# A change to a kernel

A Trainium2 kernel in Tile for eight cores. Each change is traced through the code before it is run; then its result is given, and at the end why.

## The inputs

From the reference program:

~~~python
D_MODEL = 1024
BATCH = 1
SEQ = 1024
DEPTH = 2
N_MIXERS = 2
N_GLA = (DEPTH + 1) // 2
N_DIFF = DEPTH // 2
GLA_HEADS = 4
GLA_DK = D_MODEL // 2
GLA_DV = D_MODEL
GLA_HK = GLA_DK // GLA_HEADS
GLA_HV = GLA_DV // GLA_HEADS
GLA_GATE_RANK = 16
GLA_TAU = 16.0
GLA_CHUNK = 64
DIFF_HEADS = 8
DIFF_HEAD_DIM = D_MODEL // (2 * DIFF_HEADS)
Q_BLOCK = 128
D_FF = -(-8 * D_MODEL // (3 * 256)) * 256
NORM_EPS = 1e-6
SUBLN_EPS = 1e-5
kernel_name = "hybrid_gla_diffattn_swiglu"
_drawn_inputs = setup_float32
def setup_float32(seed: int = 0) -> dict:
    key = jax.random.key(0)
    ks = jax.random.split(key, 20)
    D = D_MODEL
    def w(k, shape, fan_in):
        return jax.random.normal(k, shape, jnp.float32) * fan_in ** -0.5
    def gain(k, shape):
        return 1.0 + 0.02 * jax.random.normal(k, shape, jnp.float32)
    gla_in_w = 2 * GLA_DK + 2 * GLA_DV
    return {
        "x": jax.random.normal(ks[0], (BATCH, SEQ, D), jnp.float32),
        "gla_w_in": w(ks[1], (N_GLA, D, gla_in_w), D),
        "gla_w_gate_a": w(ks[2], (N_GLA, D, GLA_GATE_RANK), D),
        "gla_w_gate_b": w(ks[3], (N_GLA, GLA_GATE_RANK, GLA_DK), GLA_GATE_RANK),
        "gla_b_gate": 0.1 * jax.random.normal(ks[4], (N_GLA, GLA_DK), jnp.float32),
        "gla_norm": gain(ks[5], (N_GLA, GLA_HV)),
        "gla_w_out": w(ks[6], (N_GLA, GLA_DV, D), GLA_DV),
        "diff_w_in": w(ks[7], (N_DIFF, D, 3 * D), D),
        "diff_lam_q1": 0.1 * jax.random.normal(ks[8], (N_DIFF, DIFF_HEAD_DIM), jnp.float32),
        "diff_lam_k1": 0.1 * jax.random.normal(ks[9], (N_DIFF, DIFF_HEAD_DIM), jnp.float32),
        "diff_lam_q2": 0.1 * jax.random.normal(ks[10], (N_DIFF, DIFF_HEAD_DIM), jnp.float32),
        "diff_lam_k2": 0.1 * jax.random.normal(ks[11], (N_DIFF, DIFF_HEAD_DIM), jnp.float32),
        "diff_norm": gain(ks[12], (N_DIFF, 2 * DIFF_HEAD_DIM)),
        "diff_w_out": w(ks[13], (N_DIFF, D, D), D),
        "norm_mixer": gain(ks[14], (DEPTH, D)),
        "norm_ffn": gain(ks[15], (DEPTH, D)),
        "ffn_w_in": w(ks[16], (DEPTH, D, 2 * D_FF), D),
        "ffn_w_out": w(ks[17], (DEPTH, D_FF, D), D_FF),
        "norm_final": gain(ks[18], (D,)),
    }
def setup_float32(seed=0):
    import zlib
    import numpy as np
    out = dict(_drawn_inputs(seed))
    spreads = {}
    factors = {'gla_norm': 3.797,
     'diff_lam_k1': 8.0,
     'diff_lam_q2': 8.0,
     'diff_norm': 6.419,
     'norm_ffn': 2.761,
     'norm_final': 2.902}
    for name, (base, spread) in spreads.items():
        noise = np.random.default_rng([zlib.crc32(name.encode()), seed]).standard_normal(out[name].shape)
        drawn = base * np.exp(spread * noise) if base else spread * noise
        out[name] = __import__('jax').numpy.asarray(drawn.astype(out[name].dtype))
    for name, factor in factors.items():
        out[name] = (out[name] * factor).astype(out[name].dtype)
    return out
def setup_inputs():
    return {k: jnp.asarray(v).astype(jnp.bfloat16) for k, v in setup_float32(0).items()}
~~~

## The kernel

This version passes the check below.

~~~python
import math
import ml_dtypes
import numpy as np
from concourse import bass, mybir
from concourse.libnrt import ArmIdentity
from concourse.replica_groups import get_dma_mask_from_physical
BF = mybir.dt.bfloat16
F32 = mybir.dt.float32
ACT = mybir.ActivationFunctionType
ALU = mybir.AluOpType
AX = mybir.AxisListType
GROUPS = [list(range(8))]
LAMBDA_INIT = 0.8 - 0.6 * math.exp(-0.3)
F0 = 256
F1 = 96
def input_shard_spec():
    return {"x": (None, ("core_a", "core_b", "hbm"), None)}
def kernel(tc, ins, outs):
    nc = tc.nc
    out = outs[0]
    pid = nc.sync.partition_id()
    from contextlib import ExitStack
    with ExitStack() as ctx:
        cpool = ctx.enter_context(tc.sbuf_pool(name="consts", bufs=1))
        wpool = ctx.enter_context(tc.sbuf_pool(name="weights", bufs=1))
        apool = ctx.enter_context(tc.sbuf_pool(name="acts", bufs=1))
        ptp = ctx.enter_context(tc.psum_pool(name="ptp", bufs=1))
        ctx.enter_context(tc.manual_schedule(
                engines={mybir.EngineType.Pool, mybir.EngineType.PE, mybir.EngineType.DVE, mybir.EngineType.Activation}
            ))
        pstack = ctx.enter_context(ExitStack())
        mm = {}
        def psum_layout(**bufs):
            pstack.close()
            for nme, n in bufs.items():
                mm[nme] = pstack.enter_context(tc.psum_pool(name=f"ps_{nme}", bufs=n, reuse_waits="tile"))
        def bank(dt=F32, shape=None):
            return mm["bank"].tile(shape or [128, 512], dt, name="bank", tag="bank")
        psum_layout(bank=7)
        wsrc = cpool.tile([128, 512], BF, name="wsrc")
        nc.vector.memset(wsrc[:], 0.5)
        def warm(n):
            ps = bank()
            for i in range(n):
                nc.tensor.matmul(ps[:], lhsT=wsrc[:, 0:128], rhs=wsrc[:], start=(i == 0), stop=(i == n - 1))
        warm(7)
        eye = np.eye(128, dtype=np.float32)
        tri_ki = np.triu(np.ones((128, 128), np.float32))
        neg_qk = np.where(np.tril(np.ones((128, 128))) > 0, 0.0, -1e30).astype(np.float32)
        cstb_np = np.concatenate([eye, neg_qk, neg_qk.T, tri_ki], axis=1).astype(ml_dtypes.bfloat16)
        cstb_d = nc.inline_tensor(np.ascontiguousarray(cstb_np))
        cst_d = nc.inline_tensor(np.ascontiguousarray(eye))
        cstb = cpool.tile([128, 512], BF, name="cstb")
        nc.scalar.dma_start(out=cstb[:], in_=cstb_d[:, :])
        cst = cpool.tile([128, 128], F32, name="cst")
        ident_f = cst[:, 0:128]
        ident = cstb[:, 0:128]
        negqk = cstb[:, 128:256]
        negkq = cstb[:, 256:384]
        tri = cstb[:, 384:512]
        def sync_load(out, in_, gate=None):
            ld = nc.sync.dma_start(out=out, in_=in_)
            if gate is not None:
                tc.add_manual_dep(
                    ld.ins,
                    gate.ins.name,
                    mybir.DependencyInfo(mybir.DependencyClass.Sync, mybir.DependencyReason.DATA),
                    reason="weights queue behind the exchange",
                )
            return ld
        xraw = cpool.tile([128, 1024], BF, name="xraw")
        nc.sync.dma_start(out=xraw[:], in_=ins["x"][0])
        NM = 16
        vrow = cpool.tile([NM, 128], BF, name="vrow")
        nc.scalar.dma_start(out=vrow[:], in_=ins["norm_mixer"].rearrange("a (k p) -> (a k) p", p=128))
        NV = 20
        vrow2 = cpool.tile([NV, 128], BF, name="vrow2")
        head = pid // 2
        gw = ins["gla_w_in"][0].rearrange("(k p) c -> p k c", p=128)
        wvz = wpool.tile([128, 8, 144], BF, name="wvz")
        nc.sync.dma_start(out=wvz[:, :, 0:128], in_=gw[:, :, bass.ds(pid * 128 + 1024, 128)])
        nc.scalar.dma_start(
            out=wvz[:, :, 128:144],
            in_=ins["gla_w_gate_a"][0].rearrange("(k p) c -> p k c", p=128),
        )
        nc.scalar.dma_start(out=vrow2[0:16, :], in_=ins["norm_ffn"].rearrange("a (k p) -> (a k) p", p=128))
        nc.scalar.dma_start(out=vrow2[16:17, :], in_=ins["diff_norm"][:, :])
        nc.scalar.dma_start(out=vrow2[17:19, :], in_=ins["gla_norm"].rearrange("a (k p) -> (a k) p", p=128))
        nc.scalar.dma_start(out=cst[:], in_=cst_d[:, :])
        nc.sync.dma_start(out=vrow2[19:20, :], in_=ins["gla_b_gate"][:, bass.ds(head * 128, 128)])
        wb = wpool.tile([16, 128], BF, name="wb")
        nc.sync.dma_start(out=wb[:], in_=ins["gla_w_gate_b"][0][:, bass.ds(head * 128, 128)])
        wq = wpool.tile([128, 8, 128], BF, name="wq")
        wk = wpool.tile([128, 8, 128], BF, name="wk")
        wr = wpool.tile([128, 8, 128], BF, name="wr")
        wo_gla = wpool.tile([128, 8, 1024], BF, name="wo_gla", tag="womix")
        dw = ins["diff_w_in"][0].rearrange("(k p) c -> p k c", p=128)
        wdq = wpool.tile([128, 8, 128], BF, name="wdq")
        wdk = wpool.tile([128, 8, 128], BF, name="wdk")
        wdv = wpool.tile([128, 8, 128], BF, name="wdv")
        lam_in = cpool.tile([128, 4, 64], BF, name="lam_in")
        gfin = cpool.tile([128, 1024], BF, name="gfin")
        def load_ffn_in(layer, gate):
            w = ins["ffn_w_in"][layer].rearrange("(k p) c -> p k c", p=128)
            w0 = wpool.tile([128, 8, 2, F0], BF, name=f"fin0_{layer}", tag="fin0")
            w1 = wpool.tile([128, 8, 2, F1], BF, name=f"fin1_{layer}", tag="fin1")
            for u in range(2):
                sync_load(w0[:, :, u, :], w[:, :, bass.ds(pid * 352 + u * 2816, F0)], gate)
            for u in range(2):
                sync_load(w1[:, :, u, :], w[:, :, bass.ds(pid * 352 + u * 2816 + F0, F1)], gate)
            return w0, w1
        def load_ffn_out(layer, t, parts, gate):
            w = ins["ffn_w_out"][layer]
            for r in parts:
                if r < 8:
                    sync_load(
                        t[:, 2 * r : 2 * r + 2, :],
                        w[r * 352 : r * 352 + F0, :].rearrange("(t p) c -> p t c", p=128),
                        gate,
                    )
                    continue
                k = r - 8
                p = 0
                while p < 128:
                    flat = k * 128 + p
                    rr, c = divmod(flat, F1)
                    n = min(F1 - c, 128 - p)
                    row = rr * 352 + F0 + c
                    sync_load(t[p : p + n, 16 + k, :], w[row : row + n, :], gate)
                    p += n
        ones_f = cpool.tile([128, 128], F32, name="ones_f")
        nc.vector.memset(ones_f[:], 1.0)
        mhalf = cpool.tile([128, 8], F32, name="mhalf")
        nc.vector.memset(mhalf[:], -0.5)
        vcol = cpool.tile([128, NM + NV], F32, name="vcol")
        vps = ptp.tile([128, NM], BF, name="vps", tag="tp")
        nc.tensor.transpose(vps[:], vrow[:], ident[0:NM, 0:NM])
        nc.vector.tensor_copy(vcol[:, 0:NM], vps[:])
        dnorm = cpool.tile([128, 1], F32, name="dnorm")
        nbg = cpool.tile([128, 1], F32, name="nbg")
        def more_vectors():
            vps = ptp.tile([128, NV], BF, name="vps2", tag="tp")
            nc.tensor.transpose(vps[:], vrow2[:], ident[0:NV, 0:NV])
            nc.vector.tensor_copy(vcol[:, NM : NM + NV], vps[:])
            nc.vector.tensor_scalar(dnorm[:], vcol[:, 32:33], 1.0 - LAMBDA_INIT, None, ALU.mult)
            nc.vector.tensor_scalar(nbg[:], vcol[:, 35:36], -1.0, None, ALU.mult)
        def rsqrt(out_ap, in_ap, n, eps):
            nc.gpsimd.tensor_scalar(out_ap, in_ap, 1.0 / n, eps, ALU.mult, ALU.add)
            nc.gpsimd.tensor_tensor(out_ap, out_ap, mhalf[:, 0 : out_ap.shape[-1]], ALU.pow)
        class Gather:
            pass
        def norm_gather(idx, pieces, produce, finish, gcol, with_rows, mid=None):
            g = Gather()
            starts = [sum(pieces[:i]) for i in range(len(pieces))]
            where = {k0 + j: (i, j) for i, k0 in enumerate(starts) for j in range(pieces[i])}
            np_ = len(pieces)
            ss = apool.tile([128, np_], F32, name=f"ss{idx}", tag="ss")
            junk = apool.tile([128, 512], BF, name=f"sqj{idx}", tag="sqj")
            xt = apool.tile([128, 8 * 8 * 128], BF, name=f"xt{idx}", tag="xt")
            dests = [
                xt[:, k0 * 1024 : (k0 + n) * 1024].rearrange("p (r k t) -> p r k t", r=8, k=n)
                for k0, n in zip(starts, pieces)
            ]
            npay = 129 if with_rows else 1
            pay = apool.tile([128, npay], F32, name=f"pay{idx}", tag="pay")
            pall = apool.tile([128, 8, npay], F32, name=f"pall{idx}", tag="pall")
            with tc.collective(
                replica_groups=GROUPS, shared_outs=[xt[:], pall[:]], sems=np_ + 1
            ) as cc:
                produce(0, 0)
                produce(0, 1)
                for h, (k0, n) in enumerate(zip(starts, pieces)):
                    if h + 1 < np_:
                        produce(h + 1, 0)
                    xb, after = finish(h)
                    tp = ptp.tile([128, n, 128], BF, name=f"tp{idx}_{h}", tag="tp")
                    for kk in range(n):
                        nc.tensor.transpose(tp[:, kk, :], xb[:, kk * 128 : kk * 128 + 128], ident)
                    if h + 1 < np_:
                        produce(h + 1, 1)
                    nc.scalar.activation(junk[:, 0 : n * 128], xb, ACT.Square, accum_out=ss[:, h : h + 1])
                    mine = apool.tile([128, n, 128], BF, name=f"mine{idx}_{h}", tag=f"mine{h}")
                    c = gcol + k0
                    nc.vector.tensor_tensor(
                        mine[:],
                        tp[:],
                        vcol[:, c : c + n].rearrange("p (n o) -> p n o", o=1).broadcast_to([128, n, 128]),
                        ALU.mult,
                    )
                    inc = cc.remote_dma_broadcast_einops(
                        dests[h].rearrange("p r k t -> p r (k t)"),
                        mine[:].rearrange("p k t -> p (k t)"),
                        remote_sem=cc.sems[h],
                        repeat="R p f -> S p R f",
                    )
                    cc.wait_inc(cc.sems[h], inc, acquire=[dests[h]])
                    after()
                g.piece_trigger = cc.last_trigger
                g.ks = [list(range(k0, k0 + n)) for k0, n in zip(starts, pieces)]
                g.tok = lambda k, t: dests[where[k][0]][:, t, where[k][1], :]
                g.mov = lambda k, hh: dests[where[k][0]][:, 4 * hh : 4 * hh + 4, where[k][1], :]
                if idx == 0:
                    warm(7)
                if mid is not None:
                    mid(g)
                tot = apool.tile([128, 1], F32, name=f"tot{idx}", tag="tot")
                nc.vector.reduce_sum(tot[:], ss[:], axis=AX.X)
                rcol = pay[:, npay - 1 : npay]
                rsqrt(rcol, tot[:], 1024, 1e-6)
                if with_rows:
                    diag = apool.tile([128, 128], F32, name=f"diag{idx}", tag="diag")
                    nc.vector.tensor_scalar(diag[:], ident_f, rcol, None, ALU.mult)
                    rp = ptp.tile([128, 128], F32, name=f"rp{idx}", tag="tp")
                    nc.tensor.matmul(rp[:], lhsT=ones_f[:], rhs=diag[:], start=True, stop=True)
                    nc.vector.tensor_copy(pay[:, 0:128], rp[:])
                inc = cc.remote_dma_broadcast_einops(
                    pall[:], pay[:], remote_sem=cc.sems[np_], repeat="R p f -> S p R f"
                )
                cc.wait_inc(cc.sems[np_], inc, acquire=[pall[:]])
            g.trigger = cc.last_trigger
            g.pall = pall
            g.rcol = lambda t: pall[:, t, npay - 1 : npay]
            g.rows = lambda a, b: pall[:, a:b, 0:128]
            return g
        gstack = ExitStack()
        gpool = gstack.enter_context(tc.sbuf_pool(name="gla", bufs=1))
        vzp = [bank(shape=[128, 3, 144]) for _ in range(3)]
        def vz_part(h0, piece):
            for t in range(8):
                for k in h0.ks[piece]:
                    nc.tensor.matmul(
                        vzp[t // 3][:, t % 3, :],
                        lhsT=h0.tok(k, t),
                        rhs=wvz[:, k, :],
                        start=(k == 0 and t % 3 == 0),
                        stop=(k == 7 and t in (2, 5, 7)),
                    )
        rmask = gpool.tile([128, 8, 128], BF, name="rmask")
        Ko = gpool.tile([128, 8, 128], BF, name="Ko")
        A = gpool.tile([128, 8, 128], BF, name="A")
        h0 = norm_gather(
            0,
            [4, 4],
            lambda h, part: None,
            lambda h: (xraw[:, 512 * h : 512 * h + 512], lambda: None),
            0,
            True,
        )
        nc.gpsimd.memset(rmask[:], 1.0)
        nc.gpsimd.memset(rmask[:, :, 0:1], 0.0)
        nc.gpsimd.memset(Ko[:, :, 64:128], 0.0)
        nc.gpsimd.memset(A[:, :, 0:64], 0.0)
        sync_load(wk[:], gw[:, :, bass.ds(head * 128 + 512, 128)], h0.piece_trigger)
        sync_load(wq[:], gw[:, :, bass.ds(head * 128, 128)], h0.piece_trigger)
        sync_load(wr[:], gw[:, :, bass.ds(pid * 128 + 2048, 128)], h0.piece_trigger)
        for j in range(2):
            sync_load(
                wo_gla[:, 4 * j : 4 * j + 4, :],
                ins["gla_w_out"][0][j * 512 : j * 512 + 512, :].rearrange("(k p) c -> p k c", p=128),
                h0.trigger,
            )
        fin = load_ffn_in(0, h0.trigger)
        fout = wpool.tile([128, 22, 1024], BF, name="fout_0", tag="fout")
        load_ffn_out(0, fout, range(0, 3), h0.trigger)
        def fview(t):
            return t[:].rearrange("p c l -> p (c l)")
        def pair(t, c0):
            return t[:, c0 : c0 + 4, :]
        S16 = 1.0 / 16.0
        BIG = 1e38
        vz = gpool.tile([128, 8, 144], BF, name="vz")
        zT = gpool.tile([16, 1024], BF, name="zT")
        u = gpool.tile([128, 8, 128], F32, name="u", tag="g1")
        C = gpool.tile([128, 8, 128], F32, name="C", tag="g3")
        qs = gpool.tile([128, 8, 128], BF, name="qs")
        ks = gpool.tile([128, 8, 128], BF, name="ks")
        sr = gpool.tile([128, 8, 128], BF, name="sr")
        def project(w, hh):
            ps = bank()
            for k in range(8):
                nc.tensor.matmul(ps[:], lhsT=w[:, k, :], rhs=h0.mov(k, hh), start=(k == 0), stop=(k == 7))
            return ps
        def scaled(dst, ps, hh, scalar):
            nc.vector.scalar_tensor_tensor(
                dst[:, 4 * hh : 4 * hh + 4, :],
                ps[:].rearrange("p (c l) -> p c l", l=128),
                scalar,
                h0.rows(4 * hh, 4 * hh + 4),
                ALU.mult,
                ALU.mult,
            )
        vz_part(h0, 0)
        more_vectors()
        vz_part(h0, 1)
        for t in range(8):
            nc.scalar.activation(vz[:, t, :], vzp[t // 3][:, t % 3, :], ACT.Copy, scale=h0.rcol(t))
        kp = project(wk, 0)
        zps = ptp.tile([16, 8, 128], BF, name="zps", tag="tp")
        for t in range(8):
            nc.tensor.transpose(zps[:, t, :], vz[:, t, 128:144], ident)
        nc.vector.tensor_copy(zT[:], zps[:].rearrange("p a b -> p (a b)"))
        scaled(ks, kp, 0, 1.0)
        kp = project(wk, 1)
        ups = []
        for hh in range(2):
            ps = bank()
            nc.tensor.matmul(ps[:], lhsT=wb[:], rhs=zT[:, hh * 512 : hh * 512 + 512], start=True, stop=True)
            nc.scalar.activation(
                fview(u)[:, hh * 512 : hh * 512 + 512], ps[:], ACT.Softplus, scale=-1.0, bias=nbg[:]
            )
        scaled(ks, kp, 1, 1.0)
        for hh in range(2):
            hs = slice(hh * 512, hh * 512 + 512)
            nc.vector.tensor_tensor_scan(
                fview(C)[:, hs], fview(rmask)[:, hs], fview(u)[:, hs], 0.0, ALU.mult, ALU.add
            )
            if hh == 0:
                scaled(qs, project(wq, 0), 0, 128**-0.5)
        C4 = C[:].rearrange("p c (b l) -> p c b l", b=2)
        dE = gpool.tile([128, 8, 128], F32, name="dE", tag="g1")
        nc.gpsimd.tensor_tensor(dE[:], C[:], C[:, :, 127:128].broadcast_to([128, 8, 128]), ALU.subtract)
        Do = gpool.tile([128, 8, 64], F32, name="Do")
        nc.gpsimd.tensor_tensor(
            Do[:], C4[:, :, 0, :], C4[:, :, 1, 31:32].broadcast_to([128, 8, 64]), ALU.subtract
        )
        D = gpool.tile([128, 8, 2, 64], F32, name="D", tag="g2")
        for b in range(2):
            nc.vector.tensor_tensor(
                D[:, :, b, :], C4[:, :, b, :], C4[:, :, b, 31:32].broadcast_to([128, 8, 64]), ALU.subtract
            )
        scaled(qs, project(wq, 1), 1, 128**-0.5)
        Eq = gpool.tile([128, 8, 128], BF, name="Eq")
        nc.scalar.activation(fview(Eq), fview(C), ACT.Exp, scale=-S16)
        Dv = D[:].rearrange("p c b l -> p (c b l)")
        Ed = gpool.tile([128, 8, 128], BF, name="Ed")
        nc.scalar.activation(fview(Ed), Dv, ACT.Exp, scale=-S16)
        Ekd = gpool.tile([128, 8, 128], BF, name="Ekd")
        nc.scalar.activation(fview(Ekd), Dv, ACT.Exp, scale=S16)
        Ek = gpool.tile([128, 8, 128], BF, name="Ek")
        nc.scalar.activation(fview(Ek), fview(dE), ACT.Exp, scale=S16)
        Eo = gpool.tile([128, 8, 64], BF, name="Eo")
        nc.scalar.activation(Eo[:], Do[:], ACT.Exp, scale=S16)
        dec = gpool.tile([128, 8, 1], F32, name="dec")
        nc.scalar.activation(dec[:], C[:, :, 127:128], ACT.Exp, scale=-S16)
        Qe = gpool.tile([128, 8, 128], BF, name="Qe")
        nc.gpsimd.tensor_tensor(fview(Qe), fview(Eq), fview(qs), ALU.mult)
        Qd = gpool.tile([128, 8, 128], BF, name="Qd")
        nc.vector.scalar_tensor_tensor(fview(Qd), fview(Ed), BIG, fview(qs), ALU.min, ALU.mult)
        Kd = gpool.tile([128, 8, 128], BF, name="Kd")
        nc.vector.scalar_tensor_tensor(fview(Kd), fview(Ekd), BIG, fview(ks), ALU.min, ALU.mult)
        Ke = gpool.tile([128, 8, 128], BF, name="Ke")
        nc.vector.tensor_tensor(fview(Ke), fview(Ek), fview(ks), ALU.mult)
        nc.vector.tensor_tensor(Ko[:, :, 0:64], Eo[:], ks[:, :, 0:64], ALU.mult)
        rps = []
        for c0 in range(0, 8, 4):
            ps = bank(shape=[128, 4, 128])
            for j in range(4):
                for k in range(8):
                    nc.tensor.matmul(
                        ps[:, j, :], lhsT=h0.tok(k, c0 + j), rhs=wr[:, k, :], start=(k == 0), stop=(k == 7)
                    )
            rps.append(ps)
        pds, pos = [], []
        for c0 in range(0, 8, 4):
            pd = bank(shape=[128, 4, 128])
            for j in range(4):
                c = c0 + j
                nc.tensor.matmul(pd[:, j, :], lhsT=Kd[:, c, :], rhs=Qd[:, c, :], start=True, stop=True)
            pds.append(pd)
        ktp = ptp.tile([128, 8, 128], BF, name="ktp", tag="tp")
        for c in range(7):
            nc.tensor.transpose(ktp[:, c, :], Ke[:, c, :], ident)
        KeT = gpool.tile([128, 8, 128], BF, name="KeT")
        nc.scalar.activation(KeT[:, 0:7, :], ktp[:, 0:7, :], ACT.Copy)
        for n, c0 in enumerate(range(0, 8, 4)):
            for b in range(2):
                sl = slice(64 * b, 64 * b + 64)
                nc.vector.tensor_tensor(
                    A[sl, c0 : c0 + 4, sl],
                    pds[n][sl, :, sl],
                    tri[sl, sl].rearrange("p (o l) -> p o l", o=1).broadcast_to([64, 4, 64]),
                    ALU.mult,
                )
        for c0 in range(0, 8, 4):
            po = bank(shape=[128, 4, 64])
            for j in range(4):
                c = c0 + j
                nc.tensor.matmul(po[:, j, :], lhsT=Ko[:, c, :], rhs=Qd[:, c, 64:128], start=True, stop=True)
            nc.scalar.activation(A[0:64, c0 : c0 + 4, 64:128], po[0:64, :, :], ACT.Copy)
        S = gpool.tile([128, 8, 128], F32, name="S", tag="g1")
        Sb = gpool.tile([128, 8, 128], BF, name="Sb")
        for c0 in range(0, 7, 4):
            kv = bank(shape=[128, 4, 128])
            for j in range(min(4, 7 - c0)):
                c = c0 + j
                nc.tensor.matmul(kv[:, j, :], lhsT=KeT[:, c, :], rhs=vz[:, c, 0:128], start=True, stop=True)
            for j in range(min(4, 7 - c0)):
                c = c0 + j
                if c == 0:
                    nc.vector.tensor_copy(S[:, 1, :], kv[:, j, :])
                else:
                    nc.vector.scalar_tensor_tensor(
                        S[:, c + 1, :], S[:, c, :], dec[:, c, :], kv[:, j, :], ALU.mult, ALU.add
                    )
                nc.gpsimd.tensor_copy(Sb[:, c + 1, :], S[:, c + 1, :])
        for n, c0 in enumerate(range(0, 8, 4)):
            for j in range(4):
                nc.scalar.activation(sr[:, c0 + j, :], rps[n][:, j, :], ACT.Silu, scale=h0.rcol(c0 + j))
        og = gpool.tile([128, 8, 128], BF, name="og")
        sq = gpool.tile([128, 128], BF, name="sq")
        ssg = gpool.tile([128, 8, 1], F32, name="ssg")
        for c0 in range(0, 8, 4):
            po = bank(shape=[128, 4, 128])
            for j in range(4):
                c = c0 + j
                nc.tensor.matmul(po[:, j, :], lhsT=A[:, c, :], rhs=vz[:, c, 0:128], start=True, stop=(c == 0))
                if c:
                    nc.tensor.matmul(po[:, j, :], lhsT=Qe[:, c, :], rhs=Sb[:, c, :], start=False, stop=True)
            nc.vector.tensor_tensor(pair(og, c0), po[:], pair(sr, c0), ALU.mult)
            for j in range(4):
                nc.scalar.activation(sq[:], po[:, j, :], ACT.Square, accum_out=ssg[:, c0 + j, :])
        warm(18)
        oTm = apool.tile([128, 8, 128], BF, name="oTm", tag="oT")
        ssr = apool.tile([128, 8, 1], F32, name="ssr")
        with tc.collective(replica_groups=GROUPS, shared_outs=[oTm[:], ssr[:]], sems=2) as cc:
            inc = cc.remote_dma_broadcast_einops(
                oTm[:], og[:], remote_sem=cc.sems[0], rearrange="R p S f -> S p R f"
            )
            inc2 = cc.remote_dma_broadcast_einops(
                ssr[:], ssg[:], remote_sem=cc.sems[1], rearrange="R p S f -> S p R f"
            )
            cc.wait_inc(cc.sems[0], inc, acquire=[oTm[:]])
            cc.wait_inc(cc.sems[1], inc2, acquire=[ssr[:]])
        gstack.close()
        load_ffn_out(0, fout, range(3, 5), cc.last_trigger)
        rh = apool.tile([128, 4], F32, name="rh")
        nc.vector.tensor_tensor(rh[:], ssr[:, 0::2, 0], ssr[:, 1::2, 0], ALU.add)
        rsqrt(rh[:], rh[:], 256, 1e-6)
        dg = apool.tile([128, 4, 128], BF, name="dg")
        for hd in range(4):
            nc.vector.tensor_scalar(dg[:, hd, :], ident, rh[:, hd : hd + 1], None, ALU.mult)
        oT = [apool.tile([128, 4, 128], BF, name=f"oTg{j}") for j in range(2)]
        for j in range(2):
            ps = bank(shape=[128, 4, 128])
            for hd in range(4):
                nc.tensor.matmul(ps[:, hd, :], lhsT=oTm[:, 2 * hd + j, :], rhs=dg[:, hd, :], start=True, stop=True)
            if j == 0:
                nc.vector.tensor_scalar(oT[j][:], ps[:], vcol[:, 33 + j : 34 + j], None, ALU.mult)
            else:
                nc.scalar.activation(oT[j][:], ps[:], ACT.Copy, scale=vcol[:, 33 + j : 34 + j])
        x = cpool.tile([128, 1024], F32, name="xres")
        PC = [2, 2, 2, 2]
        PW = [256 * p for p in range(4)]
        xb = apool.tile([128, 1024], BF, name="xb")
        class Out:
            def __init__(self, prev):
                self.prev = prev
                self.acc = {}
            def bank(self, p):
                if p not in self.acc:
                    self.acc[p] = bank(shape=[128, 256])
                return self.acc[p]
            def finish(self, p, want_b=True):
                sl = slice(PW[p], PW[p] + 256)
                def after():
                    nc.vector.tensor_tensor(x[:, sl], self.acc[p][:], self.prev[:, sl], ALU.add)
                if want_b:
                    nc.vector.tensor_tensor(xb[:, sl], self.acc[p][:], self.prev[:, sl], ALU.add)
                return xb[:, sl], after
        class GlaOut(Out):
            def produce(self, p, part):
                for r in range(4 * part, 4 * part + 4):
                    nc.tensor.matmul(
                        self.bank(p)[:],
                        lhsT=oT[r % 2][:, r // 2, :],
                        rhs=wo_gla[:, r, PW[p] : PW[p] + 256],
                        start=(r == 0),
                        stop=(r == 7),
                    )
        def ffn(layer, hg, fin, fout, extra):
            w0, w1 = fin
            hid = [
                apool.tile([128, 8, F0], BF, name=f"hid0_{layer}", tag="hid0"),
                apool.tile([128, 8, F1], BF, name=f"hid1_{layer}", tag="hid1"),
            ]
            rec = [
                apool.tile([128, 8, F0], BF, name=f"rec0_{layer}", tag="rec0"),
                apool.tile([128, 8, F1], BF, name=f"rec1_{layer}", tag="rec1"),
            ]
            hT = {}
            flats = [rec[0][:].rearrange("p r f -> p (r f)"), rec[1][:].rearrange("p r f -> p (r f)")]
            def turn(gi):
                t0, t1 = ((0, 8), (8, 16), (16, 19), (19, 22))[gi]
                n = t1 - t0
                tp = bank(BF, shape=[128, 8, 128])
                dst = apool.tile([128, n, 128], BF, name=f"hT{layer}_{gi}", tag=f"hT{gi}")
                for j in range(n):
                    t = t0 + j
                    src = flats[0][:, t * 128 : t * 128 + 128] if t < 16 else flats[1][:, (t - 16) * 128 : (t - 15) * 128]
                    nc.tensor.transpose(tp[:, j, :], src, ident)
                    hT[t] = dst[:, j, :]
                if gi % 2 == 0:
                    nc.vector.tensor_copy(dst[:], tp[:, 0:n, :])
                else:
                    nc.scalar.activation(dst[:], tp[:, 0:n, :], ACT.Copy)
            for g, (w, F) in enumerate(((w0, F0), (w1, F1))):
                for ts in (range(5), range(5, 8)):
                    pss = {}
                    for ks_ in hg.ks:
                        for t in ts:
                            if ks_[0] == 0:
                                pss[t] = bank(shape=[128, 2, F])
                            for k in ks_:
                                nc.tensor.matmul(
                                    pss[t][:], lhsT=hg.tok(k, t), rhs=w[:, k], start=(k == 0), stop=(k == 7)
                                )
                    for t in ts:
                        sg = apool.tile([128, F], BF, name=f"sg{layer}_{g}_{t}", tag=f"sg{g}", bufs=3)
                        nc.scalar.activation(sg[:], pss[t][:, 0, :], ACT.Silu, scale=hg.rcol(t))
                        nc.vector.scalar_tensor_tensor(
                            hid[g][:, t, :], pss[t][:, 1, :], hg.rcol(t), sg[:], ALU.mult, ALU.mult
                        )
                    if g == 0 and ts[0] == 0:
                        extra()
                    if g == 1 and ts[0] == 0:
                        turn(0)
                        turn(1)
                with tc.collective(replica_groups=GROUPS, shared_outs=[rec[g][:]], sems=1) as cc:
                    inc = cc.remote_dma_broadcast_einops(
                        rec[g][:], hid[g][:], remote_sem=cc.sems[0], rearrange="R p S f -> S p R f"
                    )
                    cc.wait_inc(cc.sems[0], inc, acquire=[rec[g][:]])
            class FfnOut(Out):
                def mms(self, p, ts):
                    for t in ts:
                        nc.tensor.matmul(
                            self.bank(p)[:],
                            lhsT=hT[t],
                            rhs=fout[:, t, PW[p] : PW[p] + 256],
                            start=(t == 0),
                            stop=(t == 21),
                        )
                def produce(self, p, part):
                    if p == 0 and part == 0:
                        self.mms(0, range(16))
                        self.mms(1, range(16))
                        turn(2)
                        turn(3)
                    lo = 16 if p < 2 else 0
                    if p > 0:
                        self.mms(p, range(lo, lo + 4) if part == 0 else range(lo + 4, 22))
                    elif part == 0:
                        self.mms(p, range(lo, 22))
            return FfnOut(x)
        go = GlaOut(xraw)
        h1 = norm_gather(1, PC, go.produce, go.finish, 16, False)
        dstack = ExitStack()
        dpool = dstack.enter_context(tc.sbuf_pool(name="diff", bufs=1, reuse_waits="tile"))
        qa = [dpool.tile([128, 1024], BF, name=f"qa{a}") for a in range(2)]
        ka = [dpool.tile([128, 1024], BF, name=f"ka{a}") for a in range(2)]
        MROW = (64, 0)
        vx = dpool.tile([128, 8, 129], BF, name="vx")
        mxp = [dpool.tile([128, 8, 128], BF, name=f"mxp{a}") for a in range(2)]
        def clear():
            for a in range(2):
                lo = slice(64, 128) if a == 0 else slice(0, 64)
                nc.vector.memset(qa[a][lo, :], 0.0)
                nc.vector.memset(ka[a][lo, :], 0.0)
                nc.vector.memset(ka[a][MROW[a] : MROW[a] + 1, :], -1.0)
                nc.vector.memset(mxp[a][:], 0.0)
            nc.vector.memset(vx[:, :, 128:129], 1.0)
        load_ffn_out(0, fout, range(5, 14), h1.trigger)
        sync_load(wdq[:], dw[:, :, bass.ds(pid * 128, 128)], h1.trigger)
        sync_load(wdk[:], dw[:, :, bass.ds(pid * 128 + 1024, 128)], h1.trigger)
        sync_load(wdv[:], dw[:, :, bass.ds(pid * 128 + 2048, 128)], h1.trigger)
        for i, nme in enumerate(["diff_lam_q1", "diff_lam_k1", "diff_lam_q2", "diff_lam_k2"]):
            sync_load(lam_in[:, i, :], ins[nme][:, :].broadcast_to([128, 64]), h1.trigger)
        sync_load(gfin[:], ins["norm_final"].rearrange("(o d) -> o d", o=1).broadcast_to([128, 1024]), h1.trigger)
        ff = ffn(0, h1, fin, fout, clear)
        tok4 = lambda ap: ap.rearrange("p (c l) -> p c l", l=128)
        kb = [bank() for _ in range(2)]
        qb = [bank() for _ in range(2)]
        def qk_part(h, piece):
            for w, bs, hh in ((wdk, kb, 0), (wdq, qb, 0), (wdk, kb, 1), (wdq, qb, 1)):
                for k in h.ks[piece]:
                    nc.tensor.matmul(bs[hh][:], lhsT=w[:, k, :], rhs=h.mov(k, hh), start=(k == 0), stop=(k == 7))
        def attn_mid(h):
            for piece in range(2):
                qk_part(h, piece)
        h2 = norm_gather(2, PC, ff.produce, ff.finish, 8, True, attn_mid)
        qk_part(h2, 2)
        qk_part(h2, 3)
        wo_diff = wpool.tile([128, 8, 1024], BF, name="wo_diff", tag="womix")
        for j in range(2):
            sync_load(
                wo_diff[:, 4 * j : 4 * j + 4, :],
                ins["diff_w_out"][0][j * 512 : j * 512 + 512, :].rearrange("(k p) c -> p k c", p=128),
                h2.trigger,
            )
        fin = load_ffn_in(1, h2.trigger)
        fout = wpool.tile([128, 22, 1024], BF, name="fout_1", tag="fout")
        load_ffn_out(1, fout, range(14), h2.trigger)
        lprod = cpool.tile([128, 2, 64], F32, name="lprod")
        nc.vector.tensor_tensor(lprod[:], lam_in[:, 0::2, :], lam_in[:, 1::2, :], ALU.mult)
        lsum = cpool.tile([128, 2], F32, name="lsum")
        nc.vector.reduce_sum(lsum[:], lprod[:], axis=AX.X)
        lexp = cpool.tile([128, 2], F32, name="lexp")
        nc.scalar.activation(lexp[:], lsum[:], ACT.Exp)
        neglam = cpool.tile([128, 1], F32, name="neglam")
        nc.vector.tensor_scalar(
            neglam[:], lexp[:, 1:2], lexp[:, 0:1], LAMBDA_INIT, ALU.subtract, ALU.subtract
        )
        def evac(hh):
            for dst, bs in ((ka, kb), (qa, qb)):
                for a in range(2):
                    pr = slice(64 * a, 64 * a + 64)
                    nc.vector.tensor_tensor(
                        tok4(dst[a][pr, hh * 512 : hh * 512 + 512]),
                        tok4(bs[hh][pr, :]),
                        h2.pall[pr, 4 * hh : 4 * hh + 4, 0:128],
                        ALU.mult,
                    )
        def best(i, a):
            ps = mm["wide"].tile([128, 8, 128], F32, name="wide", tag="wide")
            flat = ps[:].rearrange("p a b -> p (a b)")
            w = (i + 1) * 128
            for c0 in range(0, w, 512):
                c1 = min(w, c0 + 512)
                nc.tensor.matmul(
                    flat[:, c0:c1],
                    lhsT=qa[a][:, i * 128 : i * 128 + 128],
                    rhs=ka[a][:, c0:c1],
                    start=True,
                    stop=(c1 < w),
                )
            nc.tensor.matmul(ps[:, i, :], lhsT=ident, rhs=negqk, start=False, stop=True)
            nc.vector.reduce_max(mxp[a][:, i, MROW[a] : MROW[a] + 1], flat[:, 0:w], axis=AX.X)
        def rows(i):
            ps = ptp.tile([128, 2, 128], F32, name="mrow", tag="tp")
            for a in range(2):
                nc.tensor.matmul(ps[:, a, :], lhsT=mxp[a][:, i, :], rhs=ident, start=True, stop=True)
            for a in range(2):
                mr = MROW[a]
                nc.scalar.activation(qa[a][mr : mr + 1, i * 128 : i * 128 + 128], ps[mr : mr + 1, a, :], ACT.Copy)
        PT = [dpool.tile([128, 36 * 128], BF, name=f"PT{a}") for a in range(2)]
        offs = [i * (i + 1) // 2 * 128 for i in range(8)]
        def probs(i):
            for a in range(2):
                for j0 in range(0, i + 1, 4):
                    j1 = min(i + 1, j0 + 4)
                    ps = bank(shape=[128, 4, 128])
                    for j in range(j0, j1):
                        nc.tensor.matmul(
                            ps[:, j - j0, :],
                            lhsT=ka[a][:, j * 128 : j * 128 + 128],
                            rhs=qa[a][:, i * 128 : i * 128 + 128],
                            start=True,
                            stop=(j < i),
                        )
                    if j1 == i + 1:
                        nc.tensor.matmul(ps[:, i - j0, :], lhsT=ident, rhs=negkq, start=False, stop=True)
                    o = offs[i] + j0 * 128
                    w = (j1 - j0) * 128
                    nc.scalar.activation(
                        PT[a][:, o : o + w], ps[:, 0 : j1 - j0, :].rearrange("p a b -> p (a b)"), ACT.Exp, scale=0.125
                    )
        od = dpool.tile([128, 8, 128], F32, name="od")
        ORDER = [1, 3, 5, 7, 6, 4, 2, 0]
        GRP = ((0, 4), (4, 7), (7, 8))
        ssd = [dpool.tile([128, b - a], F32, name=f"ssd{a}") for a, b in GRP]
        rsd = dpool.tile([128, 8, 2], F32, name="rsd")
        odT = dpool.tile([128, 8, 128], BF, name="odT")
        sqd = dpool.tile([128, 128], F32, name="sqd")
        pos = {}
        def ssq(n):
            g = 0 if n < 4 else 1 if n < 7 else 2
            return ssd[g][:, n - GRP[g][0] : n - GRP[g][0] + 1]
        def values(n):
            i = ORDER[n]
            po = bank(shape=[128, 2, 129])
            for a in range(2):
                for j in range(i + 1):
                    o = offs[i] + j * 128
                    nc.tensor.matmul(
                        po[:, a, :], lhsT=PT[a][:, o : o + 128], rhs=vx[:, j, :], start=(j == 0), stop=(j == i)
                    )
            pos[n] = dpool.tile([128, 2, 129], F32, name=f"pos{n}", tag="pos", bufs=3)
            nc.scalar.activation(pos[n][:], po[:], ACT.Copy)
        def weigh(n):
            nc.vector.reciprocal(rsd[:, n, :], pos[n][:, :, 128])
            o1 = dpool.tile([128, 128], F32, name=f"o1_{n}", tag="o1", bufs=2)
            nc.gpsimd.tensor_scalar(o1[:], pos[n][:, 1, 0:128], rsd[:, n, 1:2], neglam[:], ALU.mult, ALU.mult)
            return o1
        def combine(n, o1):
            nc.vector.scalar_tensor_tensor(
                od[:, n, :], pos[n][:, 0, 0:128], rsd[:, n, 0:1], o1[:], ALU.mult, ALU.add
            )
            nc.vector.scalar_tensor_tensor(
                sqd[:], od[:, n, :], 1.0, od[:, n, :], ALU.mult, ALU.mult, accum_out=ssq(n)
            )
        def subroot(g):
            rsqrt(ssd[g][:], ssd[g][:], 128, 1e-5)
        def subnorm(g):
            lo, hi = GRP[g]
            idx = sorted(range(lo, hi), key=lambda n: ORDER[n])
            otp = ptp.tile([128, 4, 128], BF, name="otp", tag="tp")
            for m, n in enumerate(idx):
                ob = dpool.tile([128, 128], BF, name=f"ob{n}", tag="ob", bufs=3)
                nc.vector.tensor_scalar(ob[:], od[:, n, :], ssq(n), None, ALU.mult)
                nc.tensor.transpose(otp[:, m, :], ob[:], ident)
            b0, b1 = ORDER[idx[0]], ORDER[idx[-1]]
            nc.scalar.activation(odT[:, b0 : b1 + 1 : 2, :], otp[:, 0 : hi - lo, :], ACT.Copy, scale=dnorm[:])
        def project_v(c0):
            ps = bank(shape=[128, 4, 128])
            for j in range(4):
                for k in range(8):
                    nc.tensor.matmul(
                        ps[:, j, :], lhsT=h2.tok(k, c0 + j), rhs=wdv[:, k, :], start=(k == 0), stop=(k == 7)
                    )
            for j in range(4):
                nc.scalar.activation(vx[:, c0 + j, 0:128], ps[:, j, :], ACT.Copy, scale=h2.rcol(c0 + j))
        project_v(0)
        project_v(4)
        evac(0)
        evac(1)
        psum_layout(bank=3, wide=2)
        o1s = {}
        for n in range(13):
            if n < 8:
                best(ORDER[n], 0)
            if 2 <= n < 10:
                probs(ORDER[n - 2])
            if n < 8:
                best(ORDER[n], 1)
            if 1 <= n < 9:
                rows(ORDER[n - 1])
            if 3 <= n < 11:
                values(n - 3)
            if 4 <= n < 12:
                o1s[n - 4] = weigh(n - 4)
            if n >= 5:
                combine(n - 5, o1s.pop(n - 5))
            if n == 8:
                subroot(0)
            if n == 10:
                subnorm(0)
            if n == 11:
                subroot(1)
        subroot(2)
        subnorm(1)
        warm(4)
        subnorm(2)
        psum_layout(bank=7)
        warm(8)
        oT2 = apool.tile([128, 8, 128], BF, name="oT2", tag="oT")
        with tc.collective(replica_groups=GROUPS, shared_outs=[oT2[:]], sems=1) as cc:
            inc = cc.remote_dma_broadcast_einops(
                oT2[:], odT[:], remote_sem=cc.sems[0], rearrange="R p S f -> S p R f"
            )
            cc.wait_inc(cc.sems[0], inc, acquire=[oT2[:]])
        dstack.close()
        class DiffOut(Out):
            def produce(self, p, part):
                for r in range(4 * part, 4 * part + 4):
                    nc.tensor.matmul(
                        self.bank(p)[:],
                        lhsT=oT2[:, r, :],
                        rhs=wo_diff[:, r, PW[p] : PW[p] + 256],
                        start=(r == 0),
                        stop=(r == 7),
                    )
        do = DiffOut(x)
        h3 = norm_gather(3, PC, do.produce, do.finish, 24, False)
        ff = ffn(1, h3, fin, fout, lambda: None)
        fss = apool.tile([128, 4], F32, name="fss")
        fj = apool.tile([128, 512], BF, name="fj", tag="sqj")
        ypool = ctx.enter_context(tc.sbuf_pool(name="y", bufs=1, reuse_waits="tile"))
        xg = ypool.tile([128, 1024], F32, name="xg")
        y = [ypool.tile([128, 512], BF, name=f"y{h}") for h in range(2)]
        yall = [ypool.tile([128, 8, 512], BF, name=f"yall{h}") for h in range(2)]
        with tc.collective(replica_groups=GROUPS, shared_outs=[yall[0][:], yall[1][:]], sems=2) as cc:
            ff.produce(0, 0)
            for p in range(4):
                if p < 3:
                    ff.produce(p + 1, 0)
                    ff.produce(p + 1, 1)
                ff.finish(p, False)[1]()
                sl = slice(PW[p], PW[p] + 256)
                nc.scalar.activation(fj[:, 0:256], x[:, sl], ACT.Square, accum_out=fss[:, p : p + 1])
                nc.vector.tensor_tensor(xg[:, sl], x[:, sl], gfin[:, sl], ALU.mult)
            ftot = apool.tile([128, 1], F32, name="ftot")
            nc.vector.reduce_sum(ftot[:], fss[:], axis=AX.X)
            rsqrt(ftot[:], ftot[:], 1024, 1e-6)
            nc.vector.tensor_scalar(y[0][:], xg[:, 0:512], ftot[:], None, ALU.mult)
            nc.scalar.activation(y[1][:], xg[:, 512:1024], ACT.Copy, scale=ftot[:])
            phys = {a.logical: a.pa for a in (ArmIdentity(k, n=128) for k in range(128))}
            for arm in tc.SwitchCoreId(engines=[mybir.EngineType.Pool], n=128):
                rank = arm.logical % 8
                base = arm.logical - rank
                to = phys[base]
                for h in range(2):
                    cc.remote_dma(
                        yall[h][:, rank, :],
                        y[h][:],
                        remote_sem=cc.sems[h],
                        pid=to.pnc,
                        routing_id=arm.pa.rid,
                        dma_engine_mask=get_dma_mask_from_physical(arm.pa.phys, to.phys),
                    )
                if rank == 0:
                    for h in range(2):
                        inc = sum(
                            get_dma_mask_from_physical(phys[base + r].phys, to.phys).bit_count() for r in range(8)
                        )
                        cc.wait_inc(cc.sems[h], inc, acquire=[yall[h][:]])
        ov = out[0].rearrange("(r p) f -> p r f", p=128)
        with tc.If(pid == 0):
            for h in range(2):
                nc.sync.dma_start(out=ov[:, :, 512 * h : 512 * h + 512], in_=yall[h][:])
~~~

## The check

Each version is built for the chip and then run in the instruction-level simulator with its race detector on. The run must end, and the outputs must be finite and agree with the reference within bounds. A version can fail by a data race, a semaphore race, a deadlock, NaN or inf, wrong values, a read of memory that it has not written, or a refusal by the build. The simulator fills memory that was never written with NaN and refuses most reads of bytes that still belong to an earlier tile. Tile gives a tile its slot at its first write; tiles of one tag take their slots in the order in which the code first writes them, while other ready work may be reordered; a deadlock over slots is found when the kernel is built.

## Change 1, to the kernel above

~~~diff
--- before.py
+++ after.py
@@ -644,36 +644,33 @@
                 nc.scalar.activation(qa[a][mr : mr + 1, i * 128 : i * 128 + 128], ps[mr : mr + 1, a, :], ACT.Copy)
         PT = [dpool.tile([128, 36 * 128], BF, name=f"PT{a}") for a in range(2)]
         offs = [i * (i + 1) // 2 * 128 for i in range(8)]
-        def probs(i):
-            for a in range(2):
-                for j0 in range(0, i + 1, 4):
-                    j1 = min(i + 1, j0 + 4)
-                    ps = bank(shape=[128, 4, 128])
-                    for j in range(j0, j1):
-                        nc.tensor.matmul(
-                            ps[:, j - j0, :],
-                            lhsT=ka[a][:, j * 128 : j * 128 + 128],
-                            rhs=qa[a][:, i * 128 : i * 128 + 128],
-                            start=True,
-                            stop=(j < i),
-                        )
-                    if j1 == i + 1:
-                        nc.tensor.matmul(ps[:, i - j0, :], lhsT=ident, rhs=negkq, start=False, stop=True)
-                    o = offs[i] + j0 * 128
-                    w = (j1 - j0) * 128
-                    nc.scalar.activation(
-                        PT[a][:, o : o + w], ps[:, 0 : j1 - j0, :].rearrange("p a b -> p (a b)"), ACT.Exp, scale=0.125
-                    )
+        def prob(i, a, j0):
+            j1 = min(i + 1, j0 + 4)
+            ps = bank(shape=[128, 4, 128])
+            for j in range(j0, j1):
+                nc.tensor.matmul(
+                    ps[:, j - j0, :],
+                    lhsT=ka[a][:, j * 128 : j * 128 + 128],
+                    rhs=qa[a][:, i * 128 : i * 128 + 128],
+                    start=True,
+                    stop=(j < i),
+                )
+            if j1 == i + 1:
+                nc.tensor.matmul(ps[:, i - j0, :], lhsT=ident, rhs=negkq, start=False, stop=True)
+            o = offs[i] + j0 * 128
+            w = (j1 - j0) * 128
+            nc.scalar.activation(
+                PT[a][:, o : o + w], ps[:, 0 : j1 - j0, :].rearrange("p a b -> p (a b)"), ACT.Exp, scale=0.125
+            )
         od = dpool.tile([128, 8, 128], F32, name="od")
         ORDER = [1, 3, 5, 7, 6, 4, 2, 0]
-        GRP = ((0, 4), (4, 7), (7, 8))
+        GRP = ((0, 4), (4, 8))
         ssd = [dpool.tile([128, b - a], F32, name=f"ssd{a}") for a, b in GRP]
         rsd = dpool.tile([128, 8, 2], F32, name="rsd")
         odT = dpool.tile([128, 8, 128], BF, name="odT")
-        sqd = dpool.tile([128, 128], F32, name="sqd")
         pos = {}
         def ssq(n):
-            g = 0 if n < 4 else 1 if n < 7 else 2
+            g = n // 4
             return ssd[g][:, n - GRP[g][0] : n - GRP[g][0] + 1]
         def values(n):
             i = ORDER[n]
@@ -684,17 +681,24 @@
                     nc.tensor.matmul(
                         po[:, a, :], lhsT=PT[a][:, o : o + 128], rhs=vx[:, j, :], start=(j == 0), stop=(j == i)
                     )
-            pos[n] = dpool.tile([128, 2, 129], F32, name=f"pos{n}", tag="pos", bufs=3)
-            nc.scalar.activation(pos[n][:], po[:], ACT.Copy)
+            if n < 5:
+                pos[n] = dpool.tile([128, 2, 129], F32, name=f"pos{n}", tag="pos", bufs=3)
+                nc.scalar.activation(pos[n][:], po[:], ACT.Copy)
+            else:
+                pos[n] = po
+        def recip(n):
+            nc.vector.reciprocal(rsd[:, n, :], pos[n][:, :, 128])
         def weigh(n):
-            nc.vector.reciprocal(rsd[:, n, :], pos[n][:, :, 128])
-            o1 = dpool.tile([128, 128], F32, name=f"o1_{n}", tag="o1", bufs=2)
-            nc.gpsimd.tensor_scalar(o1[:], pos[n][:, 1, 0:128], rsd[:, n, 1:2], neglam[:], ALU.mult, ALU.mult)
+            o1 = dpool.tile([128, 128], F32, name=f"o1_{n}", tag="o1", bufs=3)
+            eng = nc.gpsimd if n < 5 else nc.vector
+            eng.tensor_scalar(o1[:], pos[n][:, 1, 0:128], rsd[:, n, 1:2], neglam[:], ALU.mult, ALU.mult)
             return o1
         def combine(n, o1):
             nc.vector.scalar_tensor_tensor(
                 od[:, n, :], pos[n][:, 0, 0:128], rsd[:, n, 0:1], o1[:], ALU.mult, ALU.add
             )
+        def square(n):
+            sqd = dpool.tile([128, 128], F32, name=f"sqd{n}", tag="sqd", bufs=2)
             nc.vector.scalar_tensor_tensor(
                 sqd[:], od[:, n, :], 1.0, od[:, n, :], ALU.mult, ALU.mult, accum_out=ssq(n)
             )
@@ -725,31 +729,47 @@
         evac(1)
         psum_layout(bank=3, wide=2)
         o1s = {}
-        for n in range(13):
+        for n in range(10):
+            work = []
+            if 3 <= n:
+                work.append(lambda: values(n - 3))
+            if n < 8:
+                work.append(lambda: best(ORDER[n], 1))
+            if 1 <= n < 9:
+                work.append(lambda: rows(ORDER[n - 1]))
             if n < 8:
                 best(ORDER[n], 0)
-            if 2 <= n < 10:
-                probs(ORDER[n - 2])
-            if n < 8:
-                best(ORDER[n], 1)
-            if 1 <= n < 9:
-                rows(ORDER[n - 1])
-            if 3 <= n < 11:
-                values(n - 3)
-            if 4 <= n < 12:
+            if n >= 2:
+                i = ORDER[n - 2]
+                tiles = [(a, j0) for a in range(2) for j0 in range(0, i + 1, 4)]
+                for m, (a, j0) in enumerate(tiles):
+                    prob(i, a, j0)
+                    if m and work:
+                        work.pop()()
+            while work:
+                work.pop()()
+            if n == 8:
+                subroot(0)
+            if n >= 4:
+                recip(n - 4)
                 o1s[n - 4] = weigh(n - 4)
             if n >= 5:
                 combine(n - 5, o1s.pop(n - 5))
-            if n == 8:
-                subroot(0)
-            if n == 10:
-                subnorm(0)
-            if n == 11:
-                subroot(1)
-        subroot(2)
+                square(n - 5)
+        values(7)
+        combine(5, o1s.pop(5))
+        for n in (6, 7):
+            recip(n)
+        square(5)
+        o1s = {n: weigh(n) for n in (6, 7)}
+        for n in (6, 7):
+            combine(n, o1s[n])
+        for n in (6, 7):
+            square(n)
+        subroot(1)
+        subnorm(0)
+        warm(3)
         subnorm(1)
-        warm(4)
-        subnorm(2)
         psum_layout(bank=7)
         warm(8)
         oT2 = apool.tile([128, 8, 128], BF, name="oT2", tag="oT")
~~~

### Trace

1. The diff, hunk by hunk.
 - Hunk 1: `probs(i)` becomes `prob(i, a, j0)`, one `bank` tile per call. `GRP` goes from three groups to `((0, 4), (4, 8))`, so `ssd` is two tiles `[128, 4]` F32. The single `sqd` goes, and `ssq` uses `n // 4`.
 - Hunk 2: `values(n)` leaves `pos[n]` in PSUM for n >= 5. `recip` is split from `weigh`, `o1` gets three slots and runs on Vector for n >= 5. `square` is split from `combine`, and `sqd` becomes a tag with two slots.
 - Hunk 3: the loop runs 10 trips with a `work` list. `subroot(0)` moves within the trip, and the tail is written out after the loop.

2. Do the lambdas see the right `n`? `work.append(lambda: values(n - 3))` binds late, but `while work:` empties the list inside the same trip, before `n` changes. The list is popped from the end, so the order is `rows`, `best(…, 1)`, `values`. The comprehension over `a` and `j0` has its own scope, and `i` is assigned before its use at n >= 2. The binding is right.

3. Is each producer issued before its consumer?
 - n=0: `best(1,0)`, no tiles, then `best(1,1)`.
 - n=1: `best(3,0)`, then `rows(1)`, `best(3,1)`.
 - n=2: `best(5,0)`, then i=1 with tiles (0,0),(1,0); `rows(3)` is popped after the second, then `best(5,1)`. `prob(1,…)` reads the `qa` row that `rows(1)` wrote at n=1.
 - n=5: i=ORDER[3]=7, tiles (0,0),(0,4),(1,0),(1,4), with `rows(6)`, `best(4,1)` and `values(2)` after the second, third and fourth. `values(2)` reads `PT` for i=5, filled at n=4.
 - n=9: i=0, two tiles, then `values(6)`, whose i=2 was filled at n=8. After the loop `values(7)` reads i=0, filled at n=9.
 All of these producers precede their consumers.

4. Do the PSUM slots hold out? The layout is `bank=3, wide=2`: 3 banks, plus 2 tiles of 4096 B (4 banks), plus `ptp` with 1, making 8. For n >= 5 `po` stays held until `combine`. At n=8 the bank tiles are prob, prob, `po5`; at n=9 prob, prob, `po6`; then `po7`. The four prob tiles are released by their Exp on ScalarE, so at the end `po5`, `po6` and `po7` occupy three slots. The next bank tile is in `warm(3)`, which needs `combine(5)`. That is issued earlier on Vector and needs only `recip(5)` and `weigh(5)`. No cycle forms.

5. Are the new operands legal? The Trainium skill's PSUM page bars GpSimd from PSUM and allows a VectorE instruction one PSUM tensor input. `eng = nc.gpsimd if n < 5 else nc.vector` matches the split `if n < 5` in `values`, so GpSimd sees only SBUF copies. `combine` takes `pos` from PSUM and `o1` from SBUF. `recip` has one input. All are legal, and `po` is 2·129·4 = 1032 B, inside one bank.

6. Do the rotating SBUF tags hold? `pos` is written at trip n+3 and last read by `combine(n)` at trip n+5; slot reuse by n+3 is at trip n+6. `o1_n` is written at trip n+4 and read at n+5, so two are live in three slots. In the tail `combine(5)` comes before the `weigh` calls for 6 and 7. `sqd` is never read by another instruction.

7. Is every column of `ssd[0]` complete when `subroot(0)` is reached? Its four columns are written by `square(0)` to `square(3)` through `accum_out=ssq(n)`. The loop says `if n >= 5:` … `square(n - 5)`, at the end of the trip:
 - trip 5: `square(0)`
 - trip 6: `square(1)`
 - trip 7: `square(2)`
 - trip 8: `square(3)`
 In the new code trip 8 runs `if n == 8: subroot(0)` first, then `recip(4)`, `weigh(4)`, then `combine(3)` and `square(3)`. So at `subroot(0)` only columns 0 to 2 have been written. The old code had `if n == 8` after `combine(n - 5, …)`, which contained the squaring.

8. What does the early call touch? `rsqrt(ssd[g][:], ssd[g][:], 128, 1e-5)` is `nc.gpsimd.tensor_scalar(out_ap, in_ap, …)` over the full `[128, 4]`. Column 3 is read before any instruction has written it under the name `ssd0`. No memset of `ssd` is printed. Could scheduling rescue it? Dependencies follow the order in which the code writes the accesses. Here that yields a write-after-read and write-after-write from `subroot(0)` to `square(3)`, not a read-after-write. Pool and DVE are also listed in `tc.manual_schedule`. The column is therefore read unwritten on every schedule.

9. What state are those bytes in? `ssd0` lies in `dpool`, opened after `gstack.close()`. The bytes are either leftovers of an earlier tile, whose read the simulator refuses, or never written, hence NaN fill. The allocator's addresses are not in the printed lines, so which of the two applies is not settled. Both are a read of data that this tile does not own yet.

10. What would follow if the read went through? `square(3)` then overwrites column 3 with the raw sum of squares, and no second `subroot(0)` follows. `subnorm(0)` would scale `od[:, 3, :]` by that sum instead of its inverse root. Query block ORDER[3]=7 would be badly scaled: finite but wrong. The NaN from the fill would be replaced before it spread.

11. The second group: `square(4)` at trip 9, `square(5)` after `combine(5)`, and `square(6)` and `square(7)` all precede `subroot(1)`, so `ssd[1]` is complete. `subnorm(1)` sorts to n = 7, 6, 5, 4 with blocks 0, 2, 4, 6, and `odT[:, 0:7:2, :]` takes four tiles from `otp`, which has four. `subnorm(0)` gives 1, 3, 5, 7. These shapes agree.

12. Weighing: PSUM slots, operand rules, closures and the tail close. The one fault is certain on all schedules: `subroot(0)` at trip 8 reads column 3 of `ssd0` one `square` too early. The read comes before its wrong value reaches any output, so the forecast is an unwritten or foreign-tile read first, with wrong values behind it should the read be let through.

Verdict before the run: it reads memory that it has not written, or goes out of bounds (chance of passing: 3 in 100).

### Result

The version read memory that it had not written, or went out of bounds.

~~~text
concourse.bass_interp.WorkerFailure: Worker process crashed during simulation: 1 (exit code 1), 2 (exit code 1), 3 (exit code 1), 4 (exit code 1), 5 (exit code 1), 6 (exit code 1), 7 (exit code 1), 8 (exit code 1)
Worker 1 raised RuntimeError: Attempt to read data for sbuf tensor ssd0_1223 (id: 140) accessed memory that's potentially conflicting with
- Ekd_390 (line 337, id: 55)
(The other workers' errors are in this exception's `raised`, and on stderr.)
~~~

## Trying a fix

Step 7 found this: `subroot(0)` precedes `square(3)` in trip 8. The message's `ssd0_1223` (id 140) is `ssd[0]`; its unwritten column 3 likely still holds bytes of `Ekd_390` (line 337, id 55). The root must follow the fourth square; the second group's already does.

~~~diff
--- before.py
+++ after.py
@@ -749,6 +749,4 @@
             while work:
                 work.pop()()
-            if n == 8:
-                subroot(0)
             if n >= 4:
                 recip(n - 4)
@@ -757,4 +755,6 @@
                 combine(n - 5, o1s.pop(n - 5))
                 square(n - 5)
+            if n == 8:
+                subroot(0)
         values(7)
         combine(5, o1s.pop(5))
~~~

All four columns of `ssd[0]` are written by the end of trip 8, so `rsqrt` reads no unwritten column of it, and `subnorm(0)` comes later. The move adds no tile and no slot. The remaining risk is a hidden fault in the tail, where `po5`, `po6` and `po7` fill the three banks; `combine(5)` frees one before `warm(3)` asks, so a pass is likely. Chance of passing: 92 in 100.

The patched version passed the check.

The run confirms that with `subroot(0)` after trip 8's `square(3)` the whole version passes in the simulator; the patched version was not run on a chip. The patch cures the fault, and the only wait on another engine that it adds is the one on `square(3)`, which the data needs. It gives up the root's place ahead of `recip(4)` and `weigh(4)`. The second group needed no mending. No run tested the other hunks alone.

## Why change 1 failed

Where the simulator checks it, a read of a whole tile needs a writer for each of its columns earlier in code order. Tile derives dependencies from that order, so a `square` written after the root is made to follow the read and cannot supply it. The passing kernel called `subroot(0)` after `combine`, which then contained the squaring.

A chip would be harmed too, by the code (not run): step 10's overwrite by the raw sum would reach query block 7.

The trace in hindsight. The forecast was right in putting the read first. Steps 7 and 8 decided it, and both hold: they list `square(3)` at trip 8, place `subroot(0)` ahead of it, and find no earlier writer of column 3.

Step 4's count holds: n=8 runs i=2 and n=9 runs i=0, each with two tiles, so there are four prob tiles, and `values` is popped last, so `po5` and `po6` each follow the two of their own trip. The patched version passed with those slots unchanged.

The result settles the doubt of step 9: the bytes were an earlier tile's rather than never written. Step 10's wrong values were not run.

To carry over. When a whole-tile read of a per-column accumulation, or one of the writes that fill it, is moved, recount where each column is written, and check that the read stands after all of those writes in code order.
